# A change to a kernel

A Trainium2 kernel in raw Bass. Each change is traced through the code before it is run; then its result is given, and at the end why.

## The inputs

From the reference program:

~~~python
D_MODEL = 1024
BATCH = 1
SEQ = 2048
DEPTH = 1
DEC_BATCH = 8
DEC_SEQ = 16
PAST_LEN = 512
CHUNK = 64
HEAD_DIM = 64
N_FOX_HEADS = 8
FOX_WIDTH = N_FOX_HEADS * HEAD_DIM
SSM_CH_PER_GROUP = 16
SSM_GROUPS = 16
SSM_WIDTH = SSM_GROUPS * SSM_CH_PER_GROUP
SSM_STATE = 64
N_MEM_HEADS = 4
MEM_WIDTH = N_MEM_HEADS * HEAD_DIM
N_MEM = 256
MIX_WIDTH = FOX_WIDTH + SSM_WIDTH + MEM_WIDTH
Q_BLOCK = 128
EPS = 1e-6
IN_SIZES = (FOX_WIDTH, FOX_WIDTH, FOX_WIDTH, FOX_WIDTH, N_FOX_HEADS, SSM_WIDTH, SSM_WIDTH, MEM_WIDTH, MEM_WIDTH)
IN_COLS = 4 * FOX_WIDTH + N_FOX_HEADS + 2 * SSM_WIDTH + 2 * MEM_WIDTH
kernel_name = "hybrid_fox_s5_memory_stream_step"
~~~

The reference program's inputs, by name, type and shape:

~~~text
x_prompt: float32 [1, 2048, 1024]
x_sample: float32 [8, 16, 1024]
mem_prompt: float32 [1, 256, 1024]
cache_fox_k: float32 [1, 8, 512, 8, 64]
cache_fox_v: float32 [1, 8, 512, 8, 64]
cache_fox_logf: float32 [1, 8, 512, 8]
state_ssm_re: float32 [1, 8, 16, 64]
state_ssm_im: float32 [1, 8, 16, 64]
cache_mem_k: float32 [1, 8, 256, 4, 64]
cache_mem_v: float32 [1, 8, 256, 4, 64]
norm_g: float32 [1, 1024]
w_in: float32 [1, 1024, 3080]
b_forget: float32 [1, 8]
fox_q_norm: float32 [1, 64]
fox_k_norm: float32 [1, 64]
ssm_a_re: float32 [1, 16, 64]
ssm_a_im: float32 [1, 16, 64]
ssm_log_dt: float32 [1, 16]
ssm_b_re: float32 [1, 16, 64, 16]
ssm_b_im: float32 [1, 16, 64, 16]
ssm_c_re: float32 [1, 16, 16, 64]
ssm_c_im: float32 [1, 16, 16, 64]
ssm_d: float32 [1, 16, 16]
w_glu: float32 [1, 256, 256]
b_glu: float32 [1, 256]
mem_norm: float32 [1, 1024]
w_mem_kv: float32 [1, 1024, 512]
mem_q_norm: float32 [1, 64]
mem_k_norm: float32 [1, 64]
w_out: float32 [1, 1024, 1024]
~~~

## The kernel

This version passes the check below. Parts that the changes do not touch are left out, as marked.

~~~python
from contextlib import ExitStack
import numpy as np
import concourse.bass as bass
from concourse import mybir
P = 128
D_MODEL = 1024
KC = D_MODEL // P
SEQ = 2048
DEC_BATCH = 8
DEC_SEQ = 16
TOKENS = SEQ + DEC_BATCH * DEC_SEQ
TILES = TOKENS // P
PROMPT_TILES = SEQ // P
PAST = 512
HD = 64
FOX_HEADS = 8
FOX = FOX_HEADS * HD
GROUPS = 16
CH = 16
SSM = GROUPS * CH
STATE = 64
MEM_HEADS = 4
MEM = MEM_HEADS * HD
N_MEM = 256
EPS = 1e-6
MASKED = -1e30
C_FQ, C_FK, C_FV, C_FG = 0, FOX, 2 * FOX, 3 * FOX
C_FF = 4 * FOX
C_SU = C_FF + FOX_HEADS
C_SG = C_SU + SSM
C_MQ = C_SG + SSM
C_MG = C_MQ + MEM
C_END = C_MG + MEM
# ... lines 34 to 36 left out
ALU = mybir.AluOpType
ACT = mybir.ActivationFunctionType
AX = mybir.AxisListType
class Place:
    def __init__(self, nc, stack, prefix):
        self.nc, self.stack, self.prefix, self.sems = nc, stack, prefix, []
        stack.callback(self.clear)
    def clear(self):
        if self.sems:
            self.nc.clear_and_free_semaphores(self.sems)
            self.nc.all_engine_barrier()
    def sb(self, name, shape, dt=F32):
        return self.stack.enter_context(self.nc.sbuf_tensor(f"{self.prefix}_{name}", shape, dt))
    def ps(self, name, shape, dt=F32):
        return self.stack.enter_context(self.nc.psum_tensor(f"{self.prefix}_{name}", shape, dt))
    def sem(self, name):
        self.sems.append(self.nc.alloc_semaphore(name=f"{self.prefix}_{name}"))
        return self.sems[-1]
def fl(ap):
    return ap.bitcast(F32)
def hold(eng, sem, value, s_held):
    eng.wait_ge(sem, value)
    eng.sem_inc(s_held, 1)
# ... lines 60 to 79 left out
    def __init__(self, kind, n, nat=None, last=None, gain=None, scale=1.0, scratch=None, bias=None):
        self.kind, self.n, self.nat, self.last = kind, n, nat, last
        self.gain, self.scale, self.scratch, self.bias = gain, scale, scratch, bias
        self.heads = n // HD
def project(nc, K, name, sources, w_runs, w_dram, gain_dram, groups, schedule, banks_turned):
# ... lines 85 to 88 left out
    KT = banks_turned
    with ExitStack() as stack:
        a = Place(nc, stack, name)
        wh, wl = a.sb("wh", [P, KC, ncols], F32R), a.sb("wl", [P, KC, ncols], F32R)
        RAW = 3
# ... lines 94 to 154 left out
        def rows(t):
            if isinstance(t, int) and t >= sources[0][1]:
                return sources[1][0]
            return sources[0][0][bass.ts(t, P), :]
        def tiles(eng, body):
            for t in range(2):
                body(t, t)
            if looped:
                with eng.Fori(1, looped // 2) as i:
                    for u in range(2):
                        body(i * 2 + u, u)
            for t in range(max(looped, 2), ntiles):
                body(t, t % 2)
        def last_tile(t):
            return isinstance(t, int) and t == ntiles - 1
        def bank(t, k):
            return k % 2 if KT % 2 == 0 else (t * KT + k) % 2
        def turned_pieces(g):
            return [p for p in groups[g] if p.kind in ("heads", "turned")]
        block = stack.enter_context(nc.Block())
        @block.sync
        def _(sp):
# ... lines 177 to 197 left out
            def body(t, u):
# ... lines 199 to 202 left out
                for step in schedule:
                    if step[0] == "G":
                        for p in groups[step[1]]:
                            if p.nat:
                                sp.wait_ge(p.s_stage, t + 1)
                                sp.dma_start(p.nat(t), p.stage[:, u, :]).then_inc(p.s_out[u], 16)
                            if p.last is not None and last_tile(t):
                                sp.wait_ge(p.s_stage, t + 1)
                                sp.dma_start(p.last, p.stage[:, u, :]).then_inc(p.s_out[u], 16)
# ... lines 212 to 228 left out
        def _(pe):
            def turn_x(t, u):
                pe.wait_ge(s_x[u], (t - u) * 8 + 16)
                pe.wait_ge(s_xtl, t * 2)
                for h in range(2):
                    for c in range(4):
                        at = (4 * h + c) * P
                        last = nc.tensor.transpose(xt_ps[h][:, c, :], x[:, u, at:at + P], K.ident[:, :])
                    last.then_inc(s_xt, 1)
            def products_as_weights_come():
                for c in range(KC):
                    pe.wait_ge(s_wl, c + 1)
                    at = 0
                    for g, pieces in enumerate(groups):
                        n = sum(p.n for p in pieces)
                        for k, (xs, ws) in enumerate(((xth, wh), (xtl, wh), (xth, wl))):
                            last = nc.tensor.matmul(g_ps[g][:, 0:n], xs[:, 0, c, :], ws[:, c, at:at + n],
                                                    start=(c == 0 and k == 0), stop=(c == KC - 1 and k == 2))
                        if c == KC - 1:
                            last.then_inc(s_g[g], 1)
                        at += n
            first_product = next(step for step in schedule if step[0] == "G")
            def body(t, u):
                for step in schedule:
                    if step[0] == "X" and not last_tile(t):
                        turn_x(t + 1, 1 - u)
                    if step[0] == "G":
# ... lines 256 to 258 left out
                        pe.wait_ge(s_xtl, (t + 1) * 2)
                        if isinstance(t, int) and t == 0:
                            if step == first_product:
                                products_as_weights_come()
# ... lines 263 to 265 left out
                        for c in range(KC):
                            for k, (xs, ws) in enumerate(((xth, wh), (xtl, wh), (xth, wl))):
                                last = nc.tensor.matmul(g_ps[g][:, 0:n], xs[:, u, c, :], ws[:, c, at:at + n],
                                                        start=(c == 0 and k == 0), stop=(c == KC - 1 and k == 2))
                        last.then_inc(s_g[g], 1)
                    if step[0] == "T":
# ... lines 272 to 292 left out
        def _(act):
            act.sem_inc(s_tev, 1)
            def split_x(t, u):
                for h in range(2):
                    act.wait_ge(s_xt, t * 2 + h + 1)
                    nc.scalar.activation(xth[:, u, 4 * h:4 * h + 4, :], xt_ps[h][:, :, :], ACT.Copy).then_inc(s_xth, 1)
                act.wait_ge(s_x[u], (t - u) * 8 + 16)
                act.wait_ge(s_ssq, t)
                nc.scalar.activation(squares[:, :], x[:, u, :], ACT.Square, accum_out=ssq[:, u:u + 1]).then_inc(s_ssq, 1)
# ... lines 302 to 306 left out
            def body(t, u):
                for step in schedule:
                    if step[0] == "X" and not last_tile(t):
                        split_x(t + 1, 1 - u)
                    if step[0] == "G":
# ... lines 312 to 360 left out
        def _(dve):
            def split_x(t, u):
                for h in range(2):
                    dve.wait_ge(s_xth, t * 2 + h + 1)
                    nc.vector.tensor_tensor(xtl[:, u, 4 * h:4 * h + 4, :], xt_ps[h][:, :, :],
                                            fl(xth[:, u, 4 * h:4 * h + 4, :]), ALU.subtract).then_inc(s_xtl, 1)
# ... lines 367 to 392 left out
            def body(t, u):
                for step in schedule:
                    if step[0] == "X" and not last_tile(t):
                        split_x(t + 1, 1 - u)
                    if step[0] == "H":
# ... lines 398 to 438 left out
        def _(pool):
            heads = [p for ps in groups for p in ps if p.kind == "heads"]
            per_tile = 2 + 2 * len(heads)
            def row_rms(t, u, base):
                hold(pool, s_ssq, t + 1, s_held_pool)
                nc.gpsimd.tensor_scalar(var[:, 0:1], ssq[:, u:u + 1], 1.0 / D_MODEL, EPS, ALU.mult,
                                        ALU.add).then_inc(s_pool, 1)
                pool.wait_ge(s_pool, base + 1)
                nc.gpsimd.tensor_tensor(rstd[:, u:u + 1], var[:, 0:1], K.neghalf[:, 0:1], ALU.pow).then_inc(s_pool, 1)
                hold(pool, s_pool, base + 2, s_held_pool)
                nc.gpsimd.tensor_scalar(half[:, u:u + 1], rstd[:, u:u + 1], 0.5, None, ALU.mult).then_inc(s_rstd, 1)
            def body(t, u):
                n = 0
                for step in schedule:
                    base = t * per_tile + 2 + n
                    if step[0] == "X" and not last_tile(t):
                        for s in sum(dve_reads, []):
                            pool.wait_ge(s, t)
# ... lines 457 to 476 left out
def decay_phase(nc, K, D):
    NG = TILES * FOX_HEADS
    with ExitStack() as stack:
# ... lines 480 to 493 left out
        C = FOX_HEADS
        NS = DEC_BATCH * C
# ... lines 496 to 516 left out
        def _(pool):
            nc.gpsimd.memset(ones[:, :], 1.0).then_inc(s_ones, 1)
        @block.scalar
        def _(act):
            act.wait_ge(s_abs, 1)
            nc.scalar.activation(e[:, :], ab[:, :], ACT.Exp, scale=-1.0).then_inc(s_e, 1)
            act.wait_ge(s_e, 1)
            nc.scalar.activation(ab[:, :], e[:, :], ACT.Ln, bias=K.one[:, 0:1]).then_inc(s_ln, 1)
            act.wait_ge(s_sum, 1)
            nc.scalar.activation(hi[:, :], csum[:, :], ACT.Copy).then_inc(s_hi, 1)
# ... lines 527 to 549 left out
        def _(pe):
            pe.wait_ge(s_lf, 1)
            for i in range(4):
                for j in range(4):
                    last = nc.tensor.transpose(ps[i][0:C, j, :], lf[:, (4 * i + j) * C:(4 * i + j + 1) * C],
                                               K.ident[:, :])
                last.then_inc(s_t, 1)
            pe.wait_ge(s_cache, 16 * (PAST // P))
            for k in range(PAST // P):
                last = nc.tensor.transpose(ps[4][0:NS, k, :], cache[:, k, :, :].rearrange("p b h -> p (b h)"),
                                           K.ident[:, :])
            last.then_inc(s_t, 1)
def ssm_phase(nc, K, D, I, O):
    L = 16
    PAIRS = GROUPS // 2
    NB = SEQ // L
    NBS = NB + DEC_BATCH
    J = TOKENS // 8
    PAD = 7 * CH
    LEVELS = NB.bit_length() - 1
    NS = PAIRS * DEC_BATCH
# ... lines 571 to 573 left out
    ROUND = 12582912.0
    RE, IM = 0, 1
    with ExitStack() as stack:
# ... lines 577 to 600 left out
        before = a.sb("before", [P, 2, PAIRS, NBS])
# ... lines 602 to 611 left out
        NA, NLOAD = 2 + 2, 1 + 2 + 2 * PAIRS + 1 + 2 * PAIRS + 2
        CHUNK = GROUPS // 4 * J
        block = stack.enter_context(nc.Block())
        def ys(k):
            return u[:, 4 * k:4 * k + 4, :].rearrange("p g j -> p (g j)")
        @block.sync
        def _(sp):
            def load(dst, src, sem=None):
                sp.dma_start(dst, src).then_inc(sem or s_load, 16)
# ... lines 621 to 698 left out
        def _(dve):
            steps = [0]
            def do(ins):
                steps[0] += 1
                ins.then_inc(s_dve, 1)
                dve.wait_ge(s_dve, steps[0])
            V = nc.vector
            def mul(o, x, y):
                do(V.tensor_tensor(o, x, y, ALU.mult))
            def cmul(o_re, o_im, x_re, x_im, y_re, y_im, p, q):
                mul(p, x_re, y_re)
                mul(q, x_im, y_im)
                do(V.tensor_tensor(o_re, p, q, ALU.subtract))
                mul(p, x_re, y_im)
                mul(q, x_im, y_re)
                do(V.tensor_tensor(o_im, p, q, ALU.add))
# ... lines 715 to 743 left out
            def by_pair(x):
                return x.rearrange("p (g q) -> p g q", g=PAIRS)
# ... lines 746 to 850 left out
        def _(pe):
            T = nc.tensor
            pe.wait_ge(s_load, 16 * NLOAD)
            for k in range(2):
                last = T.transpose(ps[7][:, k * P:(k + 1) * P], craw[:, k, :], K.ident[:, :])
            last.then_inc(s_ct, 1)
            for k in range(2):
                last = T.transpose(ps[6][:, k * NS:(k + 1) * NS], hraw[:, k, :], K.ident[0:NS, 0:NS])
            last.then_inc(s_h0, 1)
            pe.wait_ge(s_wb, 1)
            for g in range(PAIRS):
                if g >= 2:
                    pe.wait_ge(s_mats, g - 1)
                for b in range(2):
                    for r in (RE, IM):
                        at = (2 * b + r) * P
                        last = T.transpose(ps[g % 2][:, at:at + P],
                                           wb[:, r, g, 8 * b:8 * b + 8, :].rearrange("p s q -> p (s q)"), K.ident[:, :])
                last.then_inc(s_wbt, 1)
            pe.wait_ge(s_bc, 1)
            for k in range(PAIRS):
                if k >= 2:
                    pe.wait_ge(s_kread, 2 * (k - 1))
                for r in range(2):
                    rows = slice(r * STATE, (r + 1) * STATE)
                    for c in (RE, IM):
                        last = T.matmul(ps[2 + 2 * r + k % 2][0:CH, 0:L * CH], bbar[rows, c, k, :],
                                        ca[rows, c, k, 0:L, :].rearrange("p t q -> p (t q)"),
                                        start=c == RE, stop=c == IM)
                last.then_inc(s_kern, 1)
            pe.wait_ge(s_kread, 2 * PAIRS)
            pe.wait_ge(s_uin, 16 * 8)
            pe.wait_ge(s_mats, PAIRS)
            for g in range(PAIRS):
                if g >= 2:
                    pe.wait_ge(s_dread, g - 1)
                for r in range(2):
                    for c in (RE, IM):
                        for b in range(2):
                            last = T.matmul(ps[2 + g % 2][r * STATE:(r + 1) * STATE, c * NBS:(c + 1) * NBS],
                                            wbt[:, g, b, c, r * STATE:(r + 1) * STATE],
                                            u[:, 2 * g + r, :].rearrange("p (c b) -> p b c", b=2)[:, b, :],
                                            start=b == 0, stop=b == 1)
                last.then_inc(s_drive, 1)
            pe.wait_ge(s_toep, 16 * 8)
            pe.wait_ge(s_before, 1)
            for g in range(GROUPS):
                if g >= 4:
                    pe.wait_ge(s_yread, g - 3)
                rows = slice(g % 2 * STATE, (g % 2 + 1) * STATE)
                halves = u[:, g, :].rearrange("p (c b) -> p b c", b=2)
                for b in range(2):
                    out = ps[g % 4][:, b * NBS:(b + 1) * NBS]
                    for k in range(b + 1):
                        T.matmul(out, toep[:, g, (b - k) * P:(b - k + 1) * P], halves[:, k, :], start=k == 0, stop=False)
                    for c in (RE, IM):
                        last = T.matmul(out, ca[rows, c, g // 2, 1 + 8 * b:9 + 8 * b, :].rearrange("p t q -> p (t q)"),
                                        before[rows, c, g // 2, :], start=False, stop=c == IM)
                last.then_inc(s_y, 1)
            for k in range(2):
                T.transpose(ps[4][0:PAIRS, k * P:(k + 1) * P], end_p[:, k, :], K.ident[:, :])
                last = T.transpose(ps[5][0:NS, k * P:(k + 1) * P], end_s[:, k, :], K.ident[:, :])
            last.then_inc(s_ends, 1)
            pe.wait_ge(s_yt, 16 * 2)
            for n in range(16):
                m, s = n // 8, n % 8
                if n >= 2:
                    pe.wait_ge(s_gtanh, n - 1)
                for c in range(2):
                    last = T.matmul(ps[n % 2][:, 0:J], wglu[:, c, m * P:(m + 1) * P], K.su[:, c, s, :],
                                    start=c == 0, stop=c == 1)
                last.then_inc(s_glu, 1)
class Block512:
    def __init__(self, h, kind, b, out):
        self.h, self.kind, self.b, self.out = h, kind, b, out
        fox = kind == "fox"
        self.key_blocks = 4 * (b + 1) if fox else N_MEM // P
        self.groups = []
        for r in range(4):
            keys = (4 * b + r + 1) * P if fox else N_MEM
            self.groups += [(r, k0, min(512, keys - k0)) for k0 in range(0, keys, 512)]
        self.tops = len(self.groups) // 4
    def first_query(self, k):
        return max(0, k - 4 * self.b) * P if self.kind == "fox" else 0
    def diagonal(self, k):
        return self.kind == "fox" and k >= 4 * self.b
LEAD = 4
LAG = 1
def attention_schedule(blocks):
    steps = [(s, k) for s, b in enumerate(blocks) for k in range(b.key_blocks)]
    start = [steps.index((s, 0)) for s in range(len(blocks))]
    todo = [(s, n) for s, b in enumerate(blocks) for n in range(len(b.groups))]
    width = [blocks[s].groups[n][2] for s, n in todo]
    total = [sum(len(b.groups) for b in blocks[:s + 1]) for s in range(len(blocks))]
    order, done, rows = [], 0, 0
    def maximum():
        nonlocal done
        s, n = todo[done]
        order.append(("max", s, n))
        done += 1
    def turn_rows():
        nonlocal rows
        while rows < len(blocks) and total[rows] <= done:
            order.append(("row", rows))
            rows += 1
    def value(v):
        if steps[v][1] == 0 and steps[v][0] % (len(blocks) // 2) == 0:
            order.append(("split", steps[v][0]))
        order.append(("value",) + steps[v])
        if v + 1 == len(steps) or steps[v + 1][1] == 0:
            order.append(("copy", steps[v][0]))
        if v and steps[v][1] == 0:
            order.append(("turn", steps[v][0] - 1))
    while done < total[0]:
        maximum()
    turn_rows()
    for g in range(2):
        order.append(("keys",) + steps[g])
    order.append(("low",) + steps[0])
    debt = 0
    for g in range(len(steps)):
        debt += max((sum(width[done:total[s]]) - debt) / (max(start[s] - LEAD, g) - g + 1)
                    for s in range(len(blocks))) if done < len(todo) else 0
        ready = rows < len(blocks) and total[rows] <= done
        if ready and g + 2 < len(steps) and steps[g + 2][0] == rows and steps[g + 2][1] == 0:
            turn_rows()
            ready = False
        if g + 2 < len(steps):
            order.append(("keys",) + steps[g + 2])
        if ready:
            turn_rows()
        must = max([total[s] for s in range(len(blocks)) if start[s] - LEAD <= g], default=0)
        while done < len(todo) and (done < must or debt >= width[done]):
            debt = max(0, debt - width[done])
            maximum()
        if g - LAG >= 2 and steps[g - LAG - 1][1] == 0:
            order.append(("norm", steps[g - LAG - 2][0]))
        if g + 1 < len(steps):
            order.append(("low",) + steps[g + 1])
        if g >= LAG:
            value(g - LAG)
    for v in range(len(steps) - LAG, len(steps)):
        value(v)
    last = len(blocks) - 1
    return order + [("turn", last), ("norm", last)]
def prompt_attention(nc, K, D):
    NPAIR = FOX_HEADS // 2
    MQ = SEQ // 2
    PB = 8
    blocks = [Block512(h, kind, b, out) for h in range(2) for kind, b, out in
              (("fox", 0, 0), ("fox", 1, 1), ("mem", 0, 4), ("fox", 2, 2), ("mem", 1, 5), ("fox", 3, 3))]
    order = attention_schedule(blocks)
    BLOCKS, HALF = len(blocks), len(blocks) // 2
    numbers = {e: m for m, e in enumerate(e for e in order if e[0] in ("max", "row"))}
    NMAX = len(numbers)
    STEPS = sum(b.key_blocks for b in blocks)
    step0 = [sum(b.key_blocks for b in blocks[:s]) for s in range(BLOCKS)]
    assert NMAX % 2 == 0 and STEPS % PB == 0
    ROW_C, ROW_MAX = HD, 96
    with ExitStack() as stack:
        a = Place(nc, stack, "attn")
        qa = [a.sb(f"qa{h}", [P, SEQ], F32R) for h in range(2)]
        qb = [a.sb(f"qb{h}", [ROW_MAX + 1, SEQ], F32R) for h in range(2)]
        ka = [a.sb(f"ka{h}", [P, SEQ], F32R) for h in range(2)]
        kb = [a.sb(f"kb{h}", [ROW_MAX + 1, SEQ], F32R) for h in range(2)]
        v = [a.sb(f"v{h}", [P, PROMPT_TILES, HD + 1]) for h in range(2)]
        mqa = [a.sb(f"mqa{h}", [P, MQ], F32R) for h in range(2)]
        mqb = [a.sb(f"mqb{h}", [HD + 1, MQ], F32R) for h in range(2)]
        mka = [a.sb(f"mka{h}", [P, N_MEM], F32R) for h in range(2)]
        mkb = [a.sb(f"mkb{h}", [HD + 1, N_MEM], F32R) for h in range(2)]
        mv = [a.sb(f"mv{h}", [P, N_MEM // P, HD + 1]) for h in range(2)]
        vh, vl = ([a.sb(f"{k}{h}", [P, PROMPT_TILES, HD + 1], F32R) for h in range(2)] for k in ("vh", "vl"))
        mvh, mvl = ([a.sb(f"{k}{h}", [P, N_MEM // P, HD + 1], F32R) for h in range(2)] for k in ("mvh", "mvl"))
# ... lines 1024 to 1026 left out
        rden = a.sb("rden", [P, 2, 4])
        out = a.sb("out", [P, 2, HALF, 4, HD])
        turned = a.sb("turned", [HD + 1, 512])
        m_ps = [a.ps(f"sm{i}", [P, 512]) for i in range(2)]
# ... lines 1031 to 1040 left out
        LOADS, VLOADS, STORES, FILLS = 6, 7, 2, 6
        block = stack.enter_context(nc.Block())
        def own(i, n, each):
            return i * each + (max(n, 0) + 1)
        @block.sync
        def _(sp):
            with sp.Fori(0, NPAIR) as i:
                for h in range(2):
                    head = i * 2 + h
                    def load(dst, src):
                        sp.dma_start(dst, src).then_inc(s_load[h], 16)
                    def vload(dst, src):
                        sp.dma_start(dst, src).then_inc(s_vload[h], 16)
                    def row(x, lo, hi):
                        return x[bass.ds(head, 1), lo:hi, 0:SEQ].rearrange("o p t -> (o p) t")
                    def mem_row(x, lo, hi, at, n):
                        return x[bass.ds(i, 1), lo:hi, at:at + n].rearrange("o p t -> (o p) t")
                    sp.wait_ge(s_norm, i * BLOCKS + (1 + h * HALF))
                    load(fl(qa[h][:, :]), row(D.q, 0, P))
                    load(fl(ka[h][0:HD, :]), row(D.k, 0, HD))
# ... lines 1061 to 1073 left out
        def _(pe):
            for s in (s_keys, s_value, s_max, s_back):
                pe.sem_inc(s, 1)
            with pe.Fori(0, NPAIR) as i:
                for what, s, *n in order:
# ... lines 1079 to 1081 left out
                    if what == "max":
                        r, k0, width = b.groups[n[0]]
                        m = numbers[what, s, n[0]]
                        bank, q = m_ps[m % 2], slice(q0 + r * P, q0 + (r + 1) * P)
                        if n[0] == 0 and s % HALF == 0:
                            pe.wait_ge(s_fill[h], FILLS)
                            pe.wait_ge(s_load[h], (i + 1) * (16 * LOADS))
                        if n[0] == 0 and s % HALF == 2:
                            pe.wait_ge(s_vload[h], (i + 1) * (16 * VLOADS))
                        pe.wait_ge(s_top, own(i, m - 1, NMAX))
# ... lines 1092 to 1094 left out
                                nc.tensor.matmul(bank[:, width - P:width], K.identb[:, :], K.causal[:, :],
                                                 start=False, stop=False)
                            nc.tensor.matmul(bank[:, 0:width], qb[h][0:ROW_C + 2, q], kb[h][0:ROW_C + 2, k0:k0 + width],
                                             start=False, stop=True).then_inc(s_max, 1)
                        else:
                            nc.tensor.matmul(bank[:, 0:width], mqa[h][:, q], mka[h][:, 0:width], start=True, stop=False)
                            nc.tensor.matmul(bank[:, 0:width], mqb[h][0:HD, q], mkb[h][0:HD, 0:width],
                                             start=False, stop=True).then_inc(s_max, 1)
                    if what == "row":
                        m = numbers[what, s]
                        pe.wait_ge(s_negmax, own(i, s + 1, BLOCKS))
                        pe.wait_ge(s_top, own(i, m - 1, NMAX))
                        for r in range(4):
                            last = nc.tensor.transpose(m_ps[m % 2][0:1, r * P:(r + 1) * P], negmax[:, s % 2, r:r + 1],
                                                       K.ident[:, :])
                        last.then_inc(s_max, 1)
                    if what == "keys":
                        k, g = n[0], step0[s] + n[0]
                        at = b.first_query(k)
                        bank, keys, q = k_ps[g % 3], slice(k * P, (k + 1) * P), slice(q0 + at, q0 + 512)
                        if k == 0:
                            pe.wait_ge(s_top, own(i, numbers["row", s] + 1, NMAX))
                        pe.wait_ge(s_exp, own(i, 2 * (g - 2), 2 * STEPS))
                        if fox:
                            nc.tensor.matmul(bank[:, at:512], ka[h][:, keys], qa[h][:, q], start=True, stop=False)
                            if b.diagonal(k):
                                nc.tensor.matmul(bank[:, at:at + P], K.causal[:, :], K.identb[:, :], start=False, stop=False)
                            nc.tensor.matmul(bank[:, at:512], kb[h][:, keys], qb[h][:, q],
                                             start=False, stop=True).then_inc(s_keys, 1)
                        else:
                            nc.tensor.matmul(bank[:, :], mka[h][:, keys], mqa[h][:, q], start=True, stop=False)
                            nc.tensor.matmul(bank[:, :], mkb[h][:, keys], mqb[h][:, q],
                                             start=False, stop=True).then_inc(s_keys, 1)
                    if what == "value":
                        k, g = n[0], step0[s] + n[0]
                        pe.wait_ge(s_low, own(i, g + 1, STEPS))
                        if k == 0 and s % HALF == 0:
                            pe.wait_ge(s_vl, own(i, 2 * (h + 1), 4))
                        if k == 0:
                            pe.wait_ge(s_copy, own(i, s - 1, BLOCKS))
                        at = b.first_query(k)
                        hi, lo = (vh[h], vl[h]) if fox else (mvh[h], mvl[h])
                        for j, (vals, part) in enumerate(((hi, probs_h), (hi, probs_l), (lo, probs_h))):
                            last = nc.tensor.matmul(v_ps[s % 2][:, at:512], vals[:, k, :], part[:, g % PB, at:512],
                                                    start=(k == 0 and j == 0), stop=(k == b.key_blocks - 1 and j == 2))
                        last.then_inc(s_value, 1)
                    if what == "turn":
                        pe.wait_ge(s_copy, own(i, s + 1, BLOCKS))
                        pe.wait_ge(s_norm, own(i, s, BLOCKS) + HALF)
                        for r in range(4):
                            last = nc.tensor.transpose(o_ps[:, r, :], turned[:, r * P:(r + 1) * P], K.ident[0:HD + 1, 0:HD + 1])
                        last.then_inc(s_back, 1)
        @block.scalar
        def _(act):
            act.sem_inc(s_exp, 1)
            act.sem_inc(s_copy, 1)
            act.sem_inc(s_vh, 1)
            for h in range(2):
                act.sem_inc(s_store[h], 16 * STORES)
            with act.Fori(0, NPAIR) as i:
                def store(h):
                    head = i * 2 + h
                    act.wait_ge(s_norm, own(i, (h + 1) * HALF, BLOCKS) + HALF)
                    act.dma_start(D.fox[0:SEQ, bass.ds(head * HD, HD)].rearrange("(t p) d -> p t d", p=P),
                                  out[:, h, 0:4, :, :].rearrange("p b t d -> p (b t) d")).then_inc(s_store[h], 16)
                    act.dma_start(D.mem[h * MQ:(h + 1) * MQ, bass.ds(i * HD, HD)].rearrange("(t p) d -> p t d", p=P),
                                  out[:, h, 4:6, :, :].rearrange("p b t d -> p (b t) d")).then_inc(s_store[h], 16)
                for what, s, *n in order:
                    if what == "copy":
                        act.wait_ge(s_value, own(i, step0[s] + blocks[s].key_blocks, STEPS))
                        act.wait_ge(s_back, own(i, s, BLOCKS))
                        nc.scalar.activation(turned[:, :], v_ps[s % 2][:, :], ACT.Copy).then_inc(s_copy, 1)
                    if what == "split":
                        h = blocks[s].h
                        act.wait_ge(s_vload[h], (i + 1) * (16 * VLOADS))
                        nc.scalar.activation(vh[h][:, :, :], v[h][:, :, :], ACT.Copy).then_inc(s_vh, 1)
                        nc.scalar.activation(mvh[h][:, :, :], mv[h][:, :, :], ACT.Copy).then_inc(s_vh, 1)
                    if what != "keys":
                        continue
                    g, at = step0[s] + n[0], blocks[s].first_query(n[0])
                    act.wait_ge(s_keys, own(i, g + 1, STEPS))
                    act.wait_ge(s_low, own(i, g - PB + 1, STEPS))
                    nc.scalar.activation(probs[:, g % PB, at:512], k_ps[g % 3][:, at:512], ACT.Exp).then_inc(s_exp, 1)
                    act.wait_ge(s_value, own(i, g - PB + 1, STEPS))
                    nc.scalar.activation(probs_h[:, g % PB, at:512], k_ps[g % 3][:, at:512], ACT.Exp).then_inc(s_exp, 1)
                    if s == HALF + 1 and n[0] == 0:
                        store(0)
                store(1)
            for h in range(2):
                act.wait_ge(s_store[h], 16 * STORES * (1 + NPAIR))
        @block.gpsimd
        def _(pool):
            for h in range(2):
                nc.gpsimd.memset(fl(kb[h][ROW_C:ROW_MAX, :]), 0.0).then_inc(s_fill[h], 1)
                nc.gpsimd.memset(fl(kb[h][ROW_MAX:ROW_MAX + 1, :]), 1.0).then_inc(s_fill[h], 1)
                nc.gpsimd.memset(fl(mkb[h][HD:HD + 1, :]), 1.0).then_inc(s_fill[h], 1)
        @block.vector
        def _(dve):
            for h in range(2):
                nc.vector.memset(fl(qb[h][ROW_C:ROW_MAX, :]), 0.0).then_inc(s_zero, 1)
                dve.wait_ge(s_zero, h + 1)
                nc.vector.memset(fl(qb[h][ROW_C:ROW_C + 2, :]), 1.0).then_inc(s_fill[h], 1)
                nc.vector.memset(v[h][:, :, HD:HD + 1], 1.0).then_inc(s_fill[h], 1)
                nc.vector.memset(mv[h][:, :, HD:HD + 1], 1.0).then_inc(s_fill[h], 1)
            for s in (s_top, s_negmax, s_rden, s_vl, s_low):
                dve.sem_inc(s, 1)
            dve.sem_inc(s_norm, 1 + HALF)
            with dve.Fori(0, NPAIR) as i:
                for what, s, *n in order:
                    b = blocks[s]
                    if what == "max":
                        r, k0, width = b.groups[n[0]]
                        m = numbers[what, s, n[0]]
                        top = tops[:, s % 2, n[0]:n[0] + 1]
                        if n[0] == 0:
                            dve.wait_ge(s_negmax, own(i, s - 1, BLOCKS))
                        dve.wait_ge(s_max, own(i, m + 1, NMAX))
                        nc.vector.tensor_reduce(top, m_ps[m % 2][:, 0:width], AX.X, ALU.max).then_inc(s_top, 1)
                        if n[0] == len(b.groups) - 1:
                            dve.wait_ge(s_top, own(i, m + 1, NMAX))
                            if s >= 2:
                                dve.wait_ge(s_max, own(i, numbers["row", s - 2] + 1, NMAX))
                            nc.vector.tensor_reduce(negmax[:, s % 2, :],
                                                    tops[:, s % 2, 0:4 * b.tops].rearrange("p (r n) -> p r n", n=b.tops),
                                                    AX.X, ALU.max, negate=True).then_inc(s_negmax, 1)
                    if what == "split":
                        for j, (x, hi, lo) in enumerate(((v, vh, vl), (mv, mvh, mvl))):
                            dve.wait_ge(s_vh, own(i, 2 * b.h + j + 1, 4))
                            nc.vector.tensor_tensor(lo[b.h][:, :, :], x[b.h][:, :, :], fl(hi[b.h][:, :, :]),
                                                    ALU.subtract).then_inc(s_vl, 1)
                    if what == "low":
                        g, at = step0[s] + n[0], b.first_query(n[0])
                        dve.wait_ge(s_exp, own(i, 2 * g + 2, 2 * STEPS))
                        dve.wait_ge(s_value, own(i, g - PB + 1, STEPS))
                        nc.vector.tensor_tensor(probs_l[:, g % PB, at:512], probs[:, g % PB, at:512],
                                                fl(probs_h[:, g % PB, at:512]), ALU.subtract).then_inc(s_low, 1)
                    if what == "row":
                        m = numbers[what, s]
                        dve.wait_ge(s_max, own(i, m + 1, NMAX))
                        q = slice(b.b * 512, (b.b + 1) * 512)
                        row = qb[b.h][ROW_MAX:ROW_MAX + 1, q] if b.kind == "fox" else mqb[b.h][HD:HD + 1, q]
                        nc.vector.tensor_copy(row, m_ps[m % 2][0:1, :]).then_inc(s_top, 1)
                    if what == "norm":
                        dve.wait_ge(s_back, own(i, s + 1, BLOCKS))
                        dve.wait_ge(s_norm, own(i, s - 1, BLOCKS) + HALF)
                        nc.vector.reciprocal(rden[:, s % 2, :], o_ps[:, :, HD]).then_inc(s_rden, 1)
                        dve.wait_ge(s_rden, own(i, s + 1, BLOCKS))
                        if s % HALF == 0:
                            dve.wait_ge(s_store[b.h], (i + 1) * (16 * STORES))
                        nc.vector.tensor_tensor(out[:, b.h, b.out, :, :], o_ps[:, :, 0:HD],
                                                rden[:, s % 2, :, None].to_broadcast([P, 4, HD]), ALU.mult).then_inc(s_norm, 1)
def sample_attention(nc, K, D, w_out):
    B, T = DEC_BATCH, DEC_SEQ
    KT = PAST // P
    HP, MP = FOX_HEADS // 2, MEM_HEADS // 2
    MROWS = MEM_HEADS * T
    KEYS = PAST + T
    with ExitStack() as stack:
        a = Place(nc, stack, "smp")
        qn, kn, mqn = a.sb("qn", [P, FOX]), a.sb("kn", [P, FOX]), a.sb("mqn", [P, MEM])
        qt, knt, mqt = a.sb("qt", [P, HP, P]), a.sb("knt", [P, HP, P]), a.sb("mqt", [P, MP, P])
        qblk = [a.sb(f"qblk{u}", [P, 32 + HP * (P + 32)]) for u in range(2)]
        mqblk = [a.sb(f"mqblk{u}", [P, 32 + MP * (MROWS + 32)]) for u in range(2)]
        kc, vc = a.sb("kc", [P, 2, KT, FOX]), a.sb("vc", [P, 2, KT, FOX])
        mk, mv = a.sb("mk", [P, 2, N_MEM // P, MEM]), a.sb("mv", [P, 2, N_MEM // P, MEM])
        vn, dec = a.sb("vn", [P, 2, FOX]), a.sb("dec", [P, 2, KEYS])
        kt, mkt = a.sb("kt", [P, 2, HP, PAST]), a.sb("mkt", [P, 2, MP, N_MEM])
        sel, rep = a.sb("sel", [P, FOX_HEADS, T]), a.sb("rep", [P, FOX_HEADS, T], BF16)
        top, negmax, den, rden = (a.sb(k, [P, 2]) for k in ("top", "negmax", "den", "rden"))
        mneg, mden, mrden = (a.sb(k, [MROWS, 2]) for k in ("mneg", "mden", "mrden"))
        probs, mprobs = a.sb("probs", [P, KEYS]), a.sb("mprobs", [MROWS, N_MEM])
# ... lines 1266 to 1278 left out
        KLOADS, LOADS = 2, 4
        block = stack.enter_context(nc.Block())
        def streams(eng, body):
            for b in range(2):
                body(b, b, 0)
            with eng.Fori(1, B // 2 - 1) as i:
                for u in range(2):
                    body(i * 2 + u, u, i)
            for b in range(B - 2, B):
                body(b, b % 2, b // 2)
        def fills(b, u, i):
            return [(f, (5 * u + f) % 2, i * 5 + (5 * u + f) // 2) for f in range(5)]
# ... lines 1291 to 1300 left out
            def one_of(b):
                return slice(b, b + 1) if isinstance(b, int) else bass.ds(b, 1)
            def load_keys(b, u):
                sp.dma_start(kc[:, u, :, :], D.cache_k[one_of(b), :, :].rearrange("o (k p) c -> p (o k) c", p=P))\
                    .then_inc(s_kload[u], 16)
                sp.dma_start(mk[:, u, :, :], D.cache_mk[one_of(b), :, :].rearrange("o (k p) c -> p (o k) c", p=P))\
                    .then_inc(s_kload[u], 16)
            def load(b, u):
                def one(dst, src):
                    sp.dma_start(dst, src).then_inc(s_load[u], 16)
                bb = one_of(b)
                one(dec[0:FOX_HEADS, u, :], D.decay_s[bb, :, :].rearrange("o h c -> (o h) c"))
                one(vc[:, u, :, :], D.cache_v[bb, :, :].rearrange("o (k p) c -> p (o k) c", p=P))
                one(mv[:, u, :, :], D.cache_mv[bb, :, :].rearrange("o (k p) c -> p (o k) c", p=P))
                one(vn[0:T, u, :], D.o_v_s.rearrange("(b t) c -> b t c", t=T)[bb, :, :].rearrange("o t c -> (o t) c"))
# ... lines 1316 to 1320 left out
            def body(b, u, i):
                bb = one_of(b)
                if not isinstance(b, int) or b + 2 < B:
                    sp.wait_ge(s_turn, b * 5 + 5)
                    load_keys(b + 2, u)
                sp.wait_ge(s_out, b + 2)
                sp.dma_start(wide[bb, :, :].rearrange("o r c -> (o r) c"), out[:, u, :]).then_inc(s_store[u], 16)
                sp.wait_ge(s_mout, b + 2)
                sp.dma_start(mwide[bb, :, :].rearrange("o r c -> (o r) c"), mout[:, u, :]).then_inc(s_store[u], 16)
                if not isinstance(b, int) or b + 2 < B:
                    load(b + 2, u)
# ... lines 1332 to 1342 left out
        def _(pool):
            nc.gpsimd.memset(sel[:, :, :], 0.0).then_inc(s_sel, 1)
            nc.gpsimd.memset(rep[:, :, :], 0.0).then_inc(s_sel, 1)
            pool.wait_ge(s_sel, 2)
            nc.gpsimd.affine_select(out=sel[:, :, :], in_=sel[:, :, :], compare_op=ALU.not_equal, fill=1.0, base=0,
                                    pattern=[[-1, FOX_HEADS], [0, T]], channel_multiplier=1).then_inc(s_sel, 1)
            nc.gpsimd.affine_select(out=rep[:, :, :], in_=rep[:, :, :], compare_op=ALU.not_equal, fill=1.0, base=0,
                                    pattern=[[0, FOX_HEADS], [-1, T]], channel_multiplier=1).then_inc(s_sel, 1)
        @block.tensor
        def _(pe):
            X = nc.tensor
# ... lines 1354 to 1361 left out
            def turn_keys(b, u, i):
                pe.wait_ge(s_kload[u], (i + 1) * (16 * KLOADS))
                for f, bank, before in fills(b, u, i):
                    pe.wait_ge(s_read[bank], before + 1)
                    for j in range(4):
                        src = (kc[:, u, j, f * P:(f + 1) * P] if f < HP else mk[:, u, j % 2, (j // 2) * P:(j // 2 + 1) * P])
                        last = X.transpose(t_ps[bank][:, j * P:(j + 1) * P], src, K.ident[:, :])
                    last.then_inc(s_turn, 1)
# ... lines 1370 to 1423 left out
            def keys(b, u, i):
                for f, bank, before in fills(b, u, i):
                    if bank == 1:
                        act.wait_ge(s_turn, b * 5 + (f + 1))
                        dst = kt[:, u, f, :] if f < HP else mkt[:, u, :, :].rearrange("p h k -> p (h k)")
                        nc.scalar.activation(dst, t_ps[1][:, :], ACT.Copy).then_inc(s_read[1], 1)
# ... lines 1430 to 1452 left out
        def _(dve):
            V = nc.vector
# ... lines 1455 to 1465 left out
            def keys(b, u, i):
                for f, bank, before in fills(b, u, i):
                    if bank == 0:
                        dve.wait_ge(s_turn, b * 5 + (f + 1))
                        dst = kt[:, u, f, :] if f < HP else mkt[:, u, :, :].rearrange("p h k -> p (h k)")
                        V.tensor_copy(dst, t_ps[0][:, :]).then_inc(s_read[0], 1)
            def blocks(b, u):
                for r in range(2):
                    rows = slice(r * HD, (r + 1) * HD)
                    V.tensor_copy(qblk[u][rows, r * T:r * T + HP * (P + 32)].rearrange("p (h w) -> p h w", h=HP)[:, :, 0:T],
                                  qt[rows, :, bass.ts(b, T)])
                    last = V.tensor_copy(mqblk[u][rows, r * T:r * T + MP * (MROWS + 32)]
                                         .rearrange("p (h w) -> p h w", h=MP)[:, :, 0:T], mqt[rows, :, bass.ts(b, T)])
                last.then_inc(s_blk, 1)
# ... lines 1480 to 1507 left out
def output_phase(nc, K, D):
    KF, KS = FOX // P, SSM // P
    with ExitStack() as stack:
# ... lines 1511 to 1522 left out
        LOADS = 5
        block = stack.enter_context(nc.Block())
        PARTS = ((0, 4), (6, 8), (4, 6))
        def tiles(eng, body):
            for t in range(2):
                body(t, t)
            with eng.Fori(1, PROMPT_TILES // 2 - 1) as i:
                for u in range(2):
                    body(i * 2 + u, u)
            for t in range(PROMPT_TILES - 2, TILES):
                body(t, t % 2)
        def rows(array, sample, t):
            if isinstance(t, int) and t == PROMPT_TILES:
                return sample
            return array[bass.ts(t, P), :]
        @block.sync
        def _(sp):
            def load(t, u):
                def one(dst, src):
                    sp.dma_start(dst, src).then_inc(s_in[u], 16)
                one(fox[:, u, 0, :], D.fox[bass.ts(t, P), :])
                one(fox[:, u, 1, :], D.fox_gate[bass.ts(t, P), :])
                one(mem[:, u, 0, :], D.mem[bass.ts(t, P), :])
                one(mem[:, u, 1, :], D.mem_gate[bass.ts(t, P), :])
                one(ssm[:, u, :, :], D.ssm[:, bass.ts(t, P)].rearrange("(c p) t -> p c t", p=P))
            def load_x(t, u):
                sp.dma_start(x[:, u, :], rows(D.x, D.xs, t)).then_inc(s_xin[u], 16)
# ... lines 1550 to 1554 left out
            def body(t, u):
                more = not isinstance(t, int) or t + 2 < TILES
                if more:
                    sp.wait_ge(s_ml, t * 3 + 3)
                    load(t + 2, u)
                for h in range(2):
                    sp.wait_ge(s_y[h], t + 1)
                sp.dma_start(rows(D.y, D.ys, t), y[:, u, :]).then_inc(s_store[u], 16)
                if more:
                    load_x(t + 2, u)
# ... lines 1565 to 1568 left out
        def _(pool):
            def body(t, u):
                pool.wait_ge(s_in[u], (t - u) * (8 * LOADS) + 16 * LOADS)
                pool.wait_ge(s_xt, t * 2 + 2)
                nc.gpsimd.tensor_tensor(mix[:, u, 0:FOX], fox[:, u, 0, :], fox[:, u, 1, :], ALU.mult).then_inc(s_mix, 1)
                nc.gpsimd.tensor_tensor(mix[:, u, FOX:], mem[:, u, 0, :], mem[:, u, 1, :], ALU.mult).then_inc(s_mix, 1)
            tiles(pool, body)
        @block.tensor
        def _(pe):
            pe.sem_inc(s_xt, 4)
            def turn(t, u):
                pe.wait_ge(s_mix, t * 2 + 2)
                pe.wait_ge(s_ml, t * 3)
                for h, n in ((0, KF), (1, MEM // P)):
                    for c in range(n):
                        at = h * FOX + c * P
                        last = nc.tensor.transpose(xt_ps[h][:, c, :], mix[:, u, at:at + P], K.ident[:, :])
                    last.then_inc(s_xt, 1)
            def body(t, u):
                for h in range(2):
                    if h == 1 and not (isinstance(t, int) and t == TILES - 1):
                        turn(t + 1, 1 - u)
                    pe.wait_ge(s_ml, t * 3 + 3)
                    pe.wait_ge(s_y[h], t)
                    for c in range(KC):
                        for k, (ms, ws) in enumerate(((mh, K.w_hi), (ml, K.w_hi), (mh, K.w_lo))):
                            last = nc.tensor.matmul(y_ps[h][:, :], ms[:, u, c, :], ws[:, c, h * 512:(h + 1) * 512],
                                                    start=(c == 0 and k == 0), stop=(c == KC - 1 and k == 2))
                    last.then_inc(s_g[h], 1)
            turn(0, 0)
            tiles(pe, body)
        @block.scalar
        def _(act):
            def split(t, u):
                for k, (lo, hi) in enumerate(PARTS):
                    if k < 2:
                        act.wait_ge(s_xt, t * 2 + k + 5)
                        src = xt_ps[k][:, 0:hi - lo, :]
                    else:
                        act.wait_ge(s_in[u], (t - u) * (8 * LOADS) + 16 * LOADS)
                        src = ssm[:, u, :, :]
                    nc.scalar.activation(mh[:, u, lo:hi, :], src, ACT.Copy).then_inc(s_mh, 1)
            def body(t, u):
                if not (isinstance(t, int) and t == TILES - 1):
                    split(t + 1, 1 - u)
            split(0, 0)
            tiles(act, body)
        @block.vector
        def _(dve):
            def split(t, u):
                for k, (lo, hi) in enumerate(PARTS):
                    dve.wait_ge(s_mh, t * 3 + (k + 1))
                    src = xt_ps[k][:, 0:hi - lo, :] if k < 2 else ssm[:, u, :, :]
                    nc.vector.tensor_tensor(ml[:, u, lo:hi, :], src, fl(mh[:, u, lo:hi, :]), ALU.subtract).then_inc(s_ml, 1)
            def body(t, u):
                for h in range(2):
                    if h == 1 and not (isinstance(t, int) and t == TILES - 1):
                        split(t + 1, 1 - u)
                    dve.wait_ge(s_g[h], t + 1)
                    if h == 0:
                        dve.wait_ge(s_store[u], (t - u) * 8 + 16)
                        dve.wait_ge(s_xin[u], (t - u) * 8 + 16)
                    cols = slice(h * 512, (h + 1) * 512)
                    nc.vector.tensor_tensor(y[:, u, cols], y_ps[h][:, :], x[:, u, cols], ALU.add).then_inc(s_y[h], 1)
# ... lines 1633 to 1636 left out
def build(nc, I, O):
    K, D = Names(), Names()
    with ExitStack() as stack:
        a = Place(nc, stack, "all")
        def scratch(name, shape):
            return nc.dram_tensor("scratch_" + name, shape, F32).ap()
# ... lines 1643 to 1669 left out
        def tile_rows(prompt, sample=None):
            def rows(t):
                if sample is not None and isinstance(t, int) and t == PROMPT_TILES:
                    return sample
                return prompt[bass.ts(t, P), :]
            return rows
# ... lines 1676 to 1709 left out
_INS = ["x_prompt", "x_sample", "mem_prompt", "cache_fox_k", "cache_fox_v", "cache_fox_logf",
# ... lines 1711 to 1714 left out
_OUTS = [("y_prompt", (1, SEQ, D_MODEL)), ("y_sample", (DEC_BATCH, DEC_SEQ, D_MODEL)),
# ... lines 1716 to 1723 left out
def kernel(**inputs):
    import concourse.bacc as bacc
    from concourse.bass_utils import run_bass_kernel_spmd
    nc = bacc.Bacc("TRN2", target_bir_lowering=False, num_devices=1)
    arrays = {f"in_{n}": np.ascontiguousarray(inputs[n]) for n in _INS}
    ins = {n: nc.dram_tensor(f"in_{n}", arrays[f"in_{n}"].shape, F32, kind="ExternalInput").ap() for n in _INS}
    outs = {n: nc.dram_tensor(f"out_{n}", shape, F32, kind="ExternalOutput").ap() for n, shape in _OUTS}
    build(nc, ins, outs)
    r = run_bass_kernel_spmd(nc, [arrays], core_ids=[0])
    return tuple(r.results[0][f"out_{n}"] for n, _ in _OUTS)
~~~

## The check

Each version is built for the chip and then run in the instruction-level simulator with its race detector on. The run must end, and the outputs must be finite and agree with the reference within bounds. A version can fail by a data race, a semaphore race, a deadlock, NaN or inf, wrong values, a read of memory that it has not written, or a refusal by the build. The simulator fills memory that was never written with NaN and refuses most reads of bytes that still belong to an earlier tile. The race detector takes semaphore waits and drains, with what follows from them, as order. Queue order serves between TensorE's matmuls and transposes, except in the row-tile case below; on another engine it does not order a compute instruction's write after an earlier compute instruction's read, whatever the distance. It also counts as data races, when nothing orders them, two engines on one PSUM bank and 32-partition quadrant, reads included; two matmuls from different row tiles of one tiling mode into one bank and quadrant; and two Pool instructions in which different Q7 cores both read or both write the same 16 partitions, the cores being counted from each operand's start partition. A wait on an engine's compute instruction covers its earlier compute instructions. Most reads of SBUF or PSUM bytes last written under another tensor's name are refused, padding included.

## Change 1, to the kernel above

~~~diff
--- before.py
+++ after.py
@@ -935,7 +935,7 @@
     def diagonal(self, k):
         return self.kind == "fox" and k >= 4 * self.b
 LEAD = 4
-LAG = 1
+LAG = 2
 def attention_schedule(blocks):
     steps = [(s, k) for s, b in enumerate(blocks) for k in range(b.key_blocks)]
     start = [steps.index((s, 0)) for s in range(len(blocks))]
~~~

### Trace

1. The diff has one hunk: `LAG` goes from 1 to 2. It is read only in `attention_schedule`: in the `norm` condition, in `value(g - LAG)`, and in the tail loop. It therefore moves the events `split`, `value`, `copy`, `turn` and `norm` one iteration later relative to `keys`, `low`, `max` and `row`. PE, ACT and DVE in `prompt_attention` all walk this `order`. Touched: `s_value`, `s_copy`, `s_back`, `s_norm`, `s_vh`, `s_vl`, the `probs*` ring of `PB = 8`, `v_ps`, `turned`, `o_ps`. No shape changes.

2. Numbers. Per half, the key blocks are fox0 4, fox1 8, mem0 2, fox2 12, mem1 2, fox3 16, so 44. `STEPS` is 88. Block s=6 owns steps 44..47, and (7,0) is step 48. Iteration g appends `keys` g+2, then maxima, a possible `norm`, `low` g+1, then `value(g-2)`.

3. Does the probability ring still fit? The second exp of step G waits `s_value` for values up to G-8. When `keys` G is emitted at g=G-2, values up to G-5 are already in the order. `low` G likewise waits only for value G-8. `keys` G waits `2 * (g - 2)` exps, which frees bank `k_ps[G % 3]` from step G-3. The ring of 8 holds the larger distance.

4. Is `norm` still after its `turn`? `turn` s-1 follows `value (s,0)` at iteration v+2. The condition `steps[g - LAG - 1][1] == 0` fires at v+3 and names `steps[g - LAG - 2][0]`, which is s-1. The shortest block has two steps, so `turn` s comes no earlier than v+4 and its `s_norm` wait is on an earlier event. `copy` s waits for `turn` s-1, which sits at the block's first value; `copy` comes at its last. These stay ordered.

5. Does ACT have work placed by something other than its own event? Yes: `if s == HALF + 1 and n[0] == 0: store(0)`, run in the `keys` event of (7,0). It is step 48, emitted at iteration 46. `store(0)` first does `act.wait_ge(s_norm, own(i, (h + 1) * HALF, BLOCKS) + HALF)`. For i=0 this is 6 + 1 + 6 = 13. `s_norm` starts at 1 + HALF = 7, so 13 needs norms 0 through 5.

6. Where is norm 5 now? `turn` 5 is emitted by `value(44)`, the first value of s=6. With the old lag that was iteration 45, before `keys` 48. With lag 2, `value(44)` is in iteration 46, behind `keys` 48, and norm 5 is in iteration 47. Being later need not stall by itself, if PE and DVE can reach norm 5 without ACT.

7. Can they? `value(44)` also appends `("split", 6)`, since `steps[v][0] % (len(blocks) // 2) == 0`. On PE, the value with `k == 0 and s % HALF == 0` does `pe.wait_ge(s_vl, own(i, 2 * (h + 1), 4))`, which for h=1, i=0 is 5. `s_vl` starts at 1 and the h=0 split gives 2, making 3. The other 2 come from DVE's split 6, which waits `s_vh` at `2 * b.h + j + 1`: 3 + 1 = 4, then 5. `s_vh` then stands at 1 + 2 = 3. Only ACT's `split` of h=1 raises it, through the copies into `vh[1]` and `mvh[1]`.

8. On ACT that split now follows `keys` 48, hence follows `store(0)`. The cycle is: ACT at `store(0)` holds for `s_norm` 13 while it stands at 12; DVE holds in split 6 for `s_vh` 4; PE holds before value 44 for `s_vl` 5, so `turn` 5 and norm 5 are never issued. Engine streams are in program order, and no other engine increments `s_vh` here. Under the old lag split 6 preceded step 48, so the cycle was absent.

9. Other places: `v_ps[s % 2]` is guarded by `s_copy`, and DVE's write of `vl` by `s_vh`; the shift removes no wait, and a race looks unlikely. The end-of-loop `store(1)` follows the last copy, and its norms need nothing more from ACT.

10. The forecast is a deadlock in the first pair at the start of the second half. It does not depend on timing, since each of the three waits needs an instruction behind another of them.

Verdict before the run: it deadlocks (chance of passing: 3 in 100).

### Result

The version deadlocked.

~~~text
DeadlockException: Deadlock detected!
simulate(): machine quiescent with 6 timeline(s) still parked — deadlock:
  Core 0: DVE waits for ACT, ACT waits for DVE.
  The program has branches, so an instruction said to be still to come may never run.
  Core 0: DVE is stuck at I-9067 (TensorTensor, kernel.py:1223): attn_values_hi (Sem113) is 3 and must be >= 4. ACT I-7598 (Activation, kernel.py:1170) adds 1 on each pass of its loop, and ACT is stuck in that loop at I-11693; 3 more instructions would add to it.
  Core 0: ACT is stuck at I-11693 (FusedRegOps, just before kernel.py:1158): attn_norm (Sem112) is 12 and must be >= 13. DVE I-8507 (TensorTensor, kernel.py:1244) adds 1 on each pass of its loop, and DVE is stuck in that loop at I-9067; 11 more instructions would add to it.
  Core 0: PL is stuck at I-9533 (EventSemaphore, just before kernel.py:46): barrier_Pool_Activation_PE_DVE_SP_gather (Sem96) is 0 and must be >= 4. ACT I-9524 (Drain) would add 1, but comes 183 instructions after I-11693, where ACT is stuck; 23 more instructions would add to it.
  Core 0: PE is stuck at I-6860 (EventSemaphore, just before kernel.py:1138): attn_values_lo (Sem114) is 3 and must be >= 5. DVE I-8432 (TensorTensor, kernel.py:1223) adds 1 on each pass of its loop, and DVE is stuck in that loop at I-9067; 3 more instructions would add to it.
  ... the rest is left out
~~~

## Trying a fix

Steps 5 to 8 found it: ACT waits in `store(0)` for `attn_norm` 13 at 12, DVE in split 6 for `attn_values_hi` 4 at 3, PE at value 44 for `attn_values_lo` 5 at 3. `store(0)` must move behind split 6, so its trigger must follow `LAG`.

~~~diff
--- before.py
+++ after.py
@@ -1178,5 +1178,5 @@
                     act.wait_ge(s_value, own(i, g - PB + 1, STEPS))
                     nc.scalar.activation(probs_h[:, g % PB, at:512], k_ps[g % 3][:, at:512], ACT.Exp).then_inc(s_exp, 1)
-                    if s == HALF + 1 and n[0] == 0:
+                    if s == HALF + 1 and n[0] == LAG - 1:
                         store(0)
                 store(1)
~~~

With `LAG` 2 the store follows keys 49, in iteration 47. Split 6, value 44 and turn 5 are in iteration 46, so ACT has made both `s_vh` increments. Norm 5 then needs only PE and DVE work whose ACT inputs are already issued. Each pair still stores once, since block 7 has 8 key blocks, and no count changes. The remaining risk is an unprinted wait in the loads, or a race hidden behind the deadlock; both look unlikely. Chance of passing: 92 in 100.

The patched version passed the check.

The run confirms that `LAG = 2` holds once `store(0)` moves to step 49; it was not run on a chip. The patch cures the cycle and adds no wait; on ACT, `store(0)` now comes after the two copies of split 6 and the two exps of step 49. "its trigger must follow `LAG`" is too strong: a fixed later key block behind split 6 and within block 7 also breaks the cycle. The printed code shows no second place to mend.

## Why change 1 failed

The deciding rule comes from the code: each engine runs its stream in order, so a wait must not need anything that lies behind it in its own stream. In the passing kernel `value(44)` fell in iteration 45, so split 6 preceded `keys` 48 and `store(0)` on ACT. The Trainium skill's page on debugging hangs lists unsatisfiable semaphore waits as a cause, so a chip would hang too (not run).

The trace in hindsight. The forecast was right. Steps 5 to 8 decided it, and the message bears out all three of their waits. Step 9 on later races is not tested by the failing run, which stopped earlier, though the patched version, with the same `LAG`, supports it. Steps 7 and 8 say that only ACT raises `s_vh`, although lines 1061 to 1073, which hold part of the SP stream, are left out; the message names ACT alone for it. Step 1's list of the places that read `LAG` leaves out `if g >= LAG`, which changes nothing in the case.

To carry over. When a change shifts events in a schedule that several engines walk, look for work attached to an unshifted event, here `store(0)` in `keys`, and check that what its wait needs does not depend on a later event of the same engine.
